# A change to a kernel

A Trainium2 kernel in raw Bass. Each change is traced through the code before it is run; then its result is given, and at the end why.

## The inputs

From the reference program:

~~~python
D_MODEL = 1024
BATCH = 1
SEQ = 1024
DEPTH = 1
CHUNK = 64
RNN_WIDTH = 1024
RNN_HEADS = 8
RNN_HEAD_DIM = RNN_WIDTH // RNN_HEADS
CONV_WIDTH = 4
LRU_C = 8.0
SGU_WIDTH = 1024
SGU_GROUPS = 8
SGU_GROUP_DIM = SGU_WIDTH // SGU_GROUPS
SGU_BLOCK = 2 * CHUNK
D_FF = 3 * D_MODEL
FFN_CONV_WIDTH = 3
N_BRANCHES = 2
N_MOD = 6
EPS = 1e-6
IN_COLS = 2 * RNN_WIDTH + 2 * SGU_WIDTH + N_BRANCHES * D_MODEL
kernel_name = "hybrid_rglru_sgu_convffn_block"
_drawn_inputs = setup_inputs
def setup_inputs(seed: int = 0) -> dict:
    key = jax.random.key(seed)
    ks = jax.random.split(key, 26)
    def nrm(k, shape, scale):
        return jax.random.normal(k, shape, jnp.float32) * scale
    a_c = jax.random.uniform(ks[12], (DEPTH, RNN_WIDTH), jnp.float32, 0.9, 0.999)
    s = a_c ** (1.0 / LRU_C)
    lru_lambda = jnp.log(s) - jnp.log1p(-s)
    return {
        "x": nrm(ks[0], (BATCH, SEQ, D_MODEL), 1.0),
        "c": nrm(ks[1], (BATCH, D_MODEL), 1.0),
        "w_ada": nrm(ks[2], (DEPTH, D_MODEL, N_MOD * D_MODEL), D_MODEL ** -0.5),
        "b_ada": nrm(ks[3], (DEPTH, N_MOD * D_MODEL), 0.02),
        "norm_mix_g": 1.0 + nrm(ks[4], (DEPTH, D_MODEL), 0.05),
        "w_in": nrm(ks[5], (DEPTH, D_MODEL, IN_COLS), D_MODEL ** -0.5),
        "rnn_conv_w": nrm(ks[6], (DEPTH, CONV_WIDTH, RNN_WIDTH), CONV_WIDTH ** -0.5),
        "rnn_conv_b": nrm(ks[7], (DEPTH, RNN_WIDTH), 0.02),
        "lru_w_a": nrm(ks[8], (DEPTH, RNN_HEADS, RNN_HEAD_DIM, RNN_HEAD_DIM), RNN_HEAD_DIM ** -0.5),
        "lru_b_a": nrm(ks[9], (DEPTH, RNN_WIDTH), 0.02),
        "lru_w_x": nrm(ks[10], (DEPTH, RNN_HEADS, RNN_HEAD_DIM, RNN_HEAD_DIM), RNN_HEAD_DIM ** -0.5),
        "lru_b_x": nrm(ks[11], (DEPTH, RNN_WIDTH), 0.02),
        "lru_lambda": lru_lambda,
        "sgu_ln_g": 1.0 + nrm(ks[13], (DEPTH, SGU_WIDTH), 0.05),
        "sgu_ln_b": nrm(ks[14], (DEPTH, SGU_WIDTH), 0.02),
        "sgu_w_s": nrm(ks[15], (DEPTH, SGU_GROUPS, SGU_BLOCK, SGU_BLOCK), SGU_BLOCK ** -0.5),
        "sgu_b_s": 1.0 + nrm(ks[16], (DEPTH, SGU_GROUPS, SGU_BLOCK), 0.1),
        "w_branch_a": nrm(ks[17], (DEPTH, RNN_WIDTH, D_MODEL), RNN_WIDTH ** -0.5),
        "w_branch_b": nrm(ks[18], (DEPTH, SGU_WIDTH, D_MODEL), SGU_WIDTH ** -0.5),
        "w_out": nrm(ks[19], (DEPTH, D_MODEL, D_MODEL), D_MODEL ** -0.5),
        "norm_ffn_g": 1.0 + nrm(ks[20], (DEPTH, D_MODEL), 0.05),
        "w_up": nrm(ks[21], (DEPTH, D_MODEL, 2 * D_FF), D_MODEL ** -0.5),
        "ffn_conv_w": nrm(ks[22], (DEPTH, FFN_CONV_WIDTH, 2 * D_FF), FFN_CONV_WIDTH ** -0.5),
        "ffn_conv_b": nrm(ks[23], (DEPTH, 2 * D_FF), 0.02),
        "w_down": nrm(ks[24], (DEPTH, D_FF, D_MODEL), D_FF ** -0.5),
        "norm_final_g": 1.0 + nrm(ks[25], (D_MODEL,), 0.05),
    }
def setup_inputs(seed=0):
    import zlib
    import numpy as np
    out = dict(_drawn_inputs(seed))
    spreads = {}
    factors = {'lru_b_a': 38.301,
     'lru_b_x': 8.0,
     'sgu_ln_g': 6.996,
     'sgu_ln_b': 28.588,
     'ffn_conv_b': 6.072,
     'rnn_conv_b': 3.577,
     'sgu_b_s': 3.564,
     'norm_ffn_g': 2.725}
    for name, (base, spread) in spreads.items():
        noise = np.random.default_rng([zlib.crc32(name.encode()), seed]).standard_normal(out[name].shape)
        drawn = base * np.exp(spread * noise) if base else spread * noise
        out[name] = __import__('jax').numpy.asarray(drawn.astype(out[name].dtype))
    for name, factor in factors.items():
        out[name] = (out[name] * factor).astype(out[name].dtype)
    return out
~~~

## The kernel

This version passes the check below. Parts that the changes do not touch are left out, as marked.

~~~python
from contextlib import ExitStack
import concourse.bass as bass
from concourse import mybir
F32 = mybir.dt.float32
F32R = mybir.dt.float32r
ALU = mybir.AluOpType
ACT = mybir.ActivationFunctionType
AX = mybir.AxisListType.X
P = 128
HALF = 512
EPS = 1e-6
LRU_C = 8.0
def build(nc, a, out):
    _, S, D = a["x"].shape
    KT = D // P
    NB = S // P
# ... lines 17 to 20 left out
    CW = a["rnn_conv_w"].shape[1]
# ... lines 22 to 31 left out
    for t, rows in enumerate(ROWS):
        at = 0
# ... lines 34 to 48 left out
    w_pa, w_pb, w_o = (tiles_of(x) for x in ("w_branch_a", "w_branch_b", "w_out"))
# ... lines 50 to 54 left out
    with ExitStack() as ctx:
        def sem(name):
            return ctx.enter_context(nc.semaphore(name))
        BASE = (nc.sbuf_base + 31) // 32 * 32
        KB = 1024
        TILE = 4 * S
        OFF = {}
        at = BASE
# ... lines 63 to 68 left out
        def place(name, shape, dt, region, offset=0):
            return nc.alloc_sbuf_tensor_at(name, [P] + shape, dt, offset=OFF[region] + offset)
        QUAD = 8 * HALF * 4
        KH = KT // 2
# ... lines 73 to 108 left out
        tg = [place(f"tg{i}", [S], F32, "T", (1 + i) * TILE) for i in range(2)]
# ... lines 110 to 115 left out
        ya_raw = [place("ya_raw0", [KH, S], F32, "H", 3 * QUAD), place("ya_raw1", [KH, S], F32, "Y")]
        yb_split = [place(f"yb_split{k}", [2, S], F32R, "Y", ((1 + k // 2) % 4) * QUAD + k % 2 * 2 * TILE) for k in range(KT)]
        merged_split = place("merged_split", [KT, 2, S], F32R, "H")
# ... lines 119 to 126 stand in the diff
                    [place(f"ada_ring{2 + i}", [D], F32, "H", 3 * QUAD + i * TILE) for i in range(2)]]
        ada_acc = [place("ada_acc0", [D], F32, "X", 7 * TILE), place("ada_acc1", [D], F32, "H", 3 * QUAD + 2 * TILE)]
        n22, n12 = (place(n, [KH, HALF], F32, "H", (i + 1) * QUAD) for i, n in enumerate(("n22", "n12")))
# ... lines 130 to 147 left out
        qf = place("qf", [S], F32, "H", QUAD)
        sqf = [place(f"sqf{i}", [HALF], F32, "H", QUAD + TILE + i * 4 * HALF) for i in range(4)]
        fin = place("fin", [KT, S], F32, "Y")
        otok = place("otok", [NB, D], F32, "Y", 8 * TILE)
# ... lines 152 to 172 left out
        rs = const("rs", [KT])
# ... lines 174 to 185 left out
        XSLOT = (1, 2, 3)
# ... lines 187 to 189 left out
        ps = [ctx.enter_context(nc.psum_tensor(f"ps{i}", [P, 2, HALF], F32)) for i in range(4)]
        def flat(t):
            return t[:, :, :].rearrange("p h t -> p (h t)")
# ... lines 193 to 201 left out
        rbc_kept, acc_ready, row_sum, row_ready, cols_ready, s1_ready, shift_ready = (
            sem(x) for x in ("rbc_kept", "acc_ready", "row_sum", "row_ready", "cols_ready", "s1_ready", "shift_ready"))
        tn_ready, norm_hi, norm_lo, spilled = sem("tn_ready"), sem("norm_hi"), sem("norm_lo"), sem("spilled")
        u_made, sum_hi, sum_lo = sem("u_made"), sem("sum_hi"), sem("sum_lo")
# ... lines 206 to 213 left out
        tg_ready, tg_spilled, tg_back = sem("tg_ready"), [sem(f"tg_spilled{i}") for i in range(2)], [sem(f"tg_back{i}") for i in range(2)]
# ... lines 215 to 220 left out
        yb_hi, yb_lo, ma_done, mb_done, mg_hi, mg_lo = (
            sem(x) for x in ("yb_hi", "yb_lo", "ma_done", "mb_done", "mg_hi", "mg_lo"))
        ring_landed, ring_used = [sem(f"ring_landed{s}") for s in range(2)], sem("ring_used")
# ... lines 224 to 228 left out
        ss_ready, ss_root, diag_ready, rbc_ready, nt_ready = (
            sem(x) for x in ("ss_ready", "ss_root", "diag_ready", "rbc_ready", "nt_ready"))
        dsh_ready, t_made = sem("dsh_ready"), sem("t_made")
# ... lines 232 to 236 left out
        tile_done, down_used, fin_ready, sqf_ready, qf_added = (
            sem(x) for x in ("tile_done", "down_used", "fin_ready", "sqf_ready", "qf_added"))
        o_psum, o_act, o_dve, stored = (sem(x) for x in ("o_psum", "o_act", "o_dve", "stored"))
        H = [slice(h * HALF, (h + 1) * HALF) for h in range(2)]
        HB = NB // 2
# ... lines 242 to 249 stand in the diff
        SEQ += [("M", 0)] + [("D", (KT // 2) * c + i) for c in range(len(CHUNKS)) for i in range(KT // 2)] + [("L", 0)]
        PLAIN = 2
        LATE = (PLAIN + 1, PLAIN + 3)
        ND = KT + KT * len(CHUNKS)
        assert CHUNKS[-1][1] == NP
        AT = {item: pos for pos, item in enumerate(SEQ)}
        BANKS = [(ps[2], ps[1]), (ps[0], ps[3])]
        V_BLOCK = {AT["G", 2 + b] if b < 6 else AT["ZU", b - 6]: b for b in range(NB)}
        ADA_AT = {AT["A", 1]: 0, AT["A", 2]: 1, AT["B", 0]: 2, AT["B", 1]: 3}
# ... lines 259 to 264 stand in the diff
            if item in (("U", 0), ("B", 3)):
                return ("A11", "A21", "A12", "A22")
# ... lines 267 to 271 left out
        first_op, n_ops, used_at, slot_of, loads, s_slots, block_unit = {}, 0, {}, [], {}, {}, {}
# ... lines 273 to 303 left out
        NB3, N3 = first_op["B", 3], first_op["O", 3]
# ... lines 305 to 321 left out
        def prev_unit(pos, kind, back=1):
            return SEQ[pos - back][1] if pos >= back and SEQ[pos - back][0] == kind else None
        def outputs_read(pos, tile):
# ... lines 325 to 333 left out
            if kind == "M":
                return down_used, KT - 1 + tile
# ... lines 336 to 344 stand in the diff
        gate_keep = nc.dram_tensor("gate_keep", (P, 2 * KT, S), F32, kind="Internal").ap()
        block = ctx.enter_context(nc.Block())
        @block.sync
        def _(sp):
# ... lines 349 to 360 left out
            def weights(pos, start=0, stop=4):
                kind, u = item = SEQ[pos]
                for name, slot, freed_by in loads[item][start:stop]:
                    if freed_by is not None:
                        sp.wait_ge(f_lo, freed_by + 1)
                    if kind in "ML":
                        i = int(name[1])
                        src = w_down[:, 2 * NP + (2 if kind == "L" else 0) + i % 2, i // 2 * HALF:(i // 2 + 1) * HALF]
                        dst = raw[slot][:, :, :].rearrange("p k c -> p (k c)")
                    elif kind == "D":
                        (k0, k1), m = CHUNKS[u // (KT // 2)], 2 * (u % (KT // 2)) + int(name[1]) - 1
                        src = w_down.rearrange("p (k t) c -> p t k c", t=2)[:, int(name[2]) - 1, k0:k1, m * P:(m + 1) * P]
                        dst = raw[slot][:, 0:k1 - k0, :]
                    else:
# ... lines 375 to 381 stand in the diff
            def load_block_diag(m):
                if m:
# ... lines 384 to 386 left out
            def spill_gate(g, s):
                sp.wait_ge(tg_ready, 2 * g + s + 1)
                place_of = int((g, s) == (0, 1)) if g < 2 else s
                sp.dma_start(gate_keep[:, 2 * g + s, :], tg[place_of][:, :]).then_inc(tg_spilled[place_of], 16)
            def gate_back(i):
                for s in range(2):
                    if i == 0:
                        sp.wait_ge(yb_ready, KT)
# ... lines 395 to 401 stand in the diff
                    if k >= 2:
                        sp.wait_ge(ring_used, KT * e + k - 1)
                    elif e == 0:
                        sp.wait_ge(yb_lo, KT)
                    elif e == 2:
                        sp.wait_ge(*used_at[first_op["B", 0] - 1])
                    else:
                        sp.wait_ge(ring_used, KT * e)
# ... lines 410 to 428 left out
            for pos in range(2, NF):
# ... lines 430 to 463 left out
                if SEQ[now] == ("ZU", 1):
                    sp.wait_ge(mixed_ready, NB)
# ... lines 466 to 468 left out
                if SEQ[now] == ("ZU", 3):
                    sp.wait_ge(*used_at[first_op["ZU", 3]])
                    sp.dma_start(ya_raw[1][:, :, :], ya_keep[:, KH:KT, :]).then_inc(kept_back[1], 16)
# ... lines 472 to 480 stand in the diff
                kind, n = PLACE_OF[part]
                if PER_PAIR[kind] * j + n > 1:
                    sp.wait_ge(part_out[kind], 16 * (PER_PAIR[kind] * j + n - 1))
                src = (part_b[hid_slot(2 * j)], part_t[hid_slot(2 * j + 1)], part_3[hid_slot(2 * j)])[kind]
                sp.dma_start(hid_keep[:, BLOCK_ORDER.index(part), :, j, :], src[:, :, :].bitcast(F32)).then_inc(part_out[kind], 16)
# ... lines 486 to 536 left out
        def _(pool):
# ... lines 538 to 542 left out
            def weight_sums(item, parts=(0, 1)):
                n0, at = first_op[item], s_slots[item]
                made = 4 * block_unit[item]
                a11, a21, a22, a12, s1 = (raw[at[x][0]][:, 0:depth[n0], :] for x in ("A11", "A21", "A22", "A12", "S1"))
                if 0 in parts:
                    if at["S1"][1] is not None:
                        pool.wait_ge(f_lo, at["S1"][1] + 1)
                    pool.wait_ge(at["A21"][1], at["A21"][2])
                    pool.wait_ge(at["A22"][1], at["A22"][2])
                    nc.gpsimd.tensor_tensor(s1, a21, a22, ALU.add).then_inc(s_made, 1)
                    pool.wait_ge(at["A11"][1], at["A11"][2])
                    pool.wait_ge(s_made, made + 1)
                    nc.gpsimd.tensor_tensor(a21, a11, a21, ALU.subtract).then_inc(s_made, 1)
                if 1 in parts:
                    pool.wait_ge(f_lo, n0 + 1)
                    pool.wait_ge(s_made, made + 2)
                    nc.gpsimd.tensor_tensor(a11, s1, a11, ALU.subtract).then_inc(s_made, 1)
                    pool.wait_ge(f_lo, n0 + 2)
                    pool.wait_ge(at["A12"][1], at["A12"][2])
                    pool.wait_ge(s_made, made + 3)
                    nc.gpsimd.tensor_tensor(s1, a12, a11, ALU.subtract).then_inc(s_made, 1)
            for pos in range(2, AT["A", 0]):
# ... lines 565 to 569 left out
                if SEQ[pos] == ("ZV", 0):
# ... lines 571 to 597 stand in the diff
                    pool.wait_ge(sum_lo, IN_LO + O_PARTS + 4)
                    nc.gpsimd.tensor_copy(qf[:, H[h]], sqf[i % 4][:, :]).then_inc(qf_added, 1)
                else:
                    pool.wait_ge(qf_added, i)
                    nc.gpsimd.tensor_tensor(qf[:, H[h]], qf[:, H[h]], sqf[i % 4][:, :], ALU.add).then_inc(qf_added, 1)
        @block.tensor
        def _(pe):
            PRODUCTS = ((0, 0), (0, 1), (1, 0))
            def token_sums(psum, h, q=q):
                for j in range(HB):
                    last = nc.tensor.matmul(psum[:, j:j + 1], q[:, h * HALF + j * P:h * HALF + (j + 1) * P],
                                            ones[:, 0:1], start=True, stop=True)
                last.then_inc(ss_ready, 1)
# ... lines 611 to 642 left out
            COLS = ps[3][:, 1, :]
# ... lines 644 to 698 left out
            def three(bank, left, lk, right, rk, first, last, onto=False):
                for w, x in PRODUCTS:
                    done = nc.tensor.matmul(bank, left[:, w, lk, :], right[:, x, rk, :],
# ... lines 702 to 710 stand in the diff
            def unit(pos, t_base=None, between=None, chunk=None):
                act_t, val_t = BANKS[pos % 2]
# ... lines 713 to 715 left out
                def t_ready(i):
                    if t_base is not None:
                        pe.wait_ge(sum_lo, t_base + i)
# ... lines 719 to 886 left out
                        branch_tile(s, k)
# ... lines 888 to 919 stand in the diff
                for k in range(KT):
# ... lines 921 to 951 left out
            def first_unit():
# ... lines 953 to 968 left out
                right = (b12, b22)
                for k, s in turns:
                    if s == 0:
                        pe.wait_ge(norm_lo, 2 * KT + k + 1)
                    done = three(BANKS[0][s][:, 1, :], wop[(NU + 2 * (k // KH) + s) % 4], k % KH, right[k // KH], k % KH,
                                 k == 0, k == KT - 1)
# ... lines 975 to 980 stand in the diff
                bank = BANKS[pos % 2][m % 2]
                if m < 2:
                    set_free(pos, m)
                else:
                    pe.wait_ge(down_used, m - 1)
# ... lines 986 to 995 left out
            def last_down(i):
                h, m = divmod(i, KT)
                n0 = first_op["L", 0]
                if i < 4:
                    if i % 2 == 0:
                        set_free(len(SEQ) - 1, i // 2)
                else:
                    pe.wait_ge(down_used, ND + i - 3)
                for kk in range(2):
                    n = n0 + 2 * (m // 4) + kk
                    ready(n)
                    pe.wait_ge(hid_lo, kk + 3)
                    x_of = hid[hid_slot(2 * NP + 2 + kk)]
                    for w, x in PRODUCTS:
                        done = nc.tensor.matmul(quarter[i % 4], wop[n % 4][:, w, m % 4, :], x_of[:, x, H[h]],
                                                start=(kk == 0 and w == 0 and x == 0), stop=(kk == 1 and w == 1))
                done.then_inc(tile_done, 1)
            first_unit()
            for pos in range(NF + 1, len(SEQ) - 1):
# ... lines 1015 to 1018 left out
                elif kind == "D":
                    unit(pos, chunk=u // (KT // 2))
                elif u >= PLAIN:
# ... lines 1022 to 1059 stand in the diff
            def hi(n):
                slot, landed, count = slot_of[n]
                act.wait_ge(landed, count)
                if n >= 4:
                    act.wait_ge(*used_at[n - 4])
                nc.scalar.activation(wop[n % 4][:, 0, 0:depth[n], :], raw[slot][:, 0:depth[n], :], ACT.Copy).then_inc(f_hi, 1)
            def snap(pos, i):
                act_t, val_t = BANKS[pos % 2]
# ... lines 1068 to 1070 left out
                dst, src = ((p1, val_t[:, 0, :]), (p5, act_t[:, 1, :]), (u2, val_t[:, 0, :]))[i]
# ... lines 1072 to 1283 left out
            for pos in range(2, AT["A", 0]):
# ... lines 1285 to 1288 left out
                for w in range(7):
# ... lines 1290 to 1331 left out
                    if m is not None and w == 4:
                        gate_pair(m, BANKS[(pos - 1) % 2])
                        decay(m, hi, n0 + 8)
                    if m is not None and w == 6:
# ... lines 1336 to 1346 stand in the diff
                for w in range(4):
                    if SEQ[pos] == ("A", 0):
# ... lines 1349 to 1353 left out
                            yb_high(k)
                    if kind == "B" and i and w == 2:
# ... lines 1356 to 1375 stand in the diff
                    act.wait_ge(q2_added, m)
                nc.scalar.activation(sq_o[:, :], xT[:, m, :], ACT.Square).then_inc(sq2_ready, 1)
            for i in range(3):
# ... lines 1379 to 1394 stand in the diff
            hi(N3 + 3)
            proj_square(5)
            def square(m, h, read, added, done):
                act.wait_ge(read, added)
                nc.scalar.activation(sq[:, H[h]], xT[:, m, H[h]], ACT.Square).then_inc(done, 1)
            def token_root(h, psum, count):
                act.wait_ge(ss_ready, count)
                nc.scalar.activation(rs[:, HB * h:HB * h + HB], psum[:, 0:HB], ACT.Sqrt, bias=epsc, scale=1.0 / D)\
                    .then_inc(ss_root, 1)
# ... lines 1404 to 1505 left out
            for pos in range(NF + PLAIN, len(SEQ) - 1):
# ... lines 1507 to 1517 left out
                for w in range(7):
# ... lines 1519 to 1553 left out
                    if w == 6 and kind == "U":
                        tap(u, 0, pos)
                        if u == PLAIN:
# ... lines 1557 to 1562 stand in the diff
                if i >= 4:
                    act.wait_ge(qf_added, i - 3)
                nc.scalar.activation(sqf[i % 4][:, :], xT[:, m, H[h]], ACT.Square).then_inc(sqf_ready, 1)
                nc.scalar.activation(fin[:, m, H[h]], xT[:, m, H[h]], ACT.Identity, scale=C("norm_final_g", m))\
                    .then_inc(fin_ready, 1)
# ... lines 1568 to 1574 stand in the diff
                finish(i)
# ... lines 1576 to 1588 stand in the diff
        def _(dve):
# ... lines 1590 to 1595 left out
            def step(ins):
                dve.wait_ge(vch, step_number(ins))
            def lo(n):
                dve.wait_ge(f_hi, n + 1)
                kd = depth[n]
                V.tensor_tensor(wop[n % 4][:, 1, 0:kd, :], raw[slot_of[n][0]][:, 0:kd, :], wop[n % 4][:, 0, 0:kd, :].bitcast(F32),
                                ALU.subtract).then_inc(f_lo, 1)
            def join(pos, i):
                act_t, val_t = BANKS[pos % 2]
# ... lines 1605 to 1649 left out
            def mod_pieces(p, ks):
                acc, mine = part_acc[p], [k for k in range(KT) if k not in PE_ROWS[p]]
                for k in ks:
# ... lines 1653 to 1655 left out
                    else:
                        ins = V.scalar_tensor_tensor(acc[:, :], ada_w[p][:, k, :], cact[:, k:k + 1], acc[:, :], ALU.mult, ALU.add)
# ... lines 1658 to 1865 left out
            def ada_piece(e, k):
# ... lines 1867 to 1872 left out
                else:
                    dve.wait_ge(ring_used, KT * e + k)
                    V.scalar_tensor_tensor(acc[:, :], w[:, :], cact[:, k:k + 1], acc[:, :], ALU.mult, ALU.add)\
                     .then_inc(ring_used, 1)
                if k == KT - 1:
                    dve.wait_ge(ring_used, KT * e + KT)
                    dve.sem_inc(ada_sum, 1)
            def mod_part(e, bank):
# ... lines 1881 to 1905 stand in the diff
                gate = gate_a if kind == "A" else gate_b
                for w in range(4):
                    if SEQ[pos] == ("A", 0):
# ... lines 1909 to 1929 left out
                    if w == 2:
                        gate(2 * i)
# ... lines 1932 to 1966 stand in the diff
            def rms_diag(h):
                dve.wait_ge(ss_root, 1 + h)
                step(inverse_root(h))
# ... lines 1970 to 1992 left out
            def proj_half(s, h):
# ... lines 1994 to 1998 left out
                V.scalar_tensor_tensor(xT[:, m, H[h]], ps[s][:, h, :], g1h[:, m:m + 1], xT[:, m, H[h]],
                                       ALU.mult, ALU.add).then_inc(x2_ready if h else x2_half, 1)
            for i in range(3):
                pos = AT["O", i]
                n0 = first_op["O", i]
                for w in range(7):
                    if w >= 4:
# ... lines 2006 to 2022 stand in the diff
                        proj_evict(pos, 0)
            proj_evict(AT["O", 2], 1)
# ... lines 2025 to 2264 left out
                    if w == 6 and kind == "D":
                        evict(pos, 0)
# ... lines 2267 to 2272 stand in the diff
                dve.wait_ge(tile_done, KT + i + 1)
                V.scalar_tensor_tensor(xT[:, m, H[h]], quarter[i % 4], mod[:, 5 * KT + m:5 * KT + m + 1],
# ... lines 2275 to 2292 stand in the diff
            dve.wait_ge(diag_ready, 4)
            for i in range(HB, NB):
# ... lines 2295 to 2309 left out
~~~

## The check

Each version is built for the chip and then run in the instruction-level simulator with its race detector on. The run must end, and the outputs must be finite and agree with the reference within bounds. A version can fail by a data race, a semaphore race, a deadlock, NaN or inf, wrong values, a read of memory that it has not written, or a refusal by the build. The simulator fills memory that was never written with NaN and refuses most reads of bytes that still belong to an earlier tile. The race detector takes semaphore waits and drains, with what follows from them, as order. Queue order serves between TensorE's matmuls and transposes, except in the row-tile case below; on another engine it does not order a compute instruction's write after an earlier compute instruction's read, whatever the distance. It also counts as data races, when nothing orders them, two engines on one PSUM bank and 32-partition quadrant, reads included; two matmuls from different row tiles of one tiling mode into one bank and quadrant; and two Pool instructions in which different Q7 cores both read or both write the same 16 partitions, the cores being counted from each operand's start partition. A wait on an engine's compute instruction covers its earlier compute instructions. Most reads of SBUF or PSUM bytes last written under another tensor's name are refused, padding included.

## Change 1, to the kernel above

~~~diff
--- before.py
+++ after.py
@@ -119,8 +119,7 @@
         xT = place("xT", [KT, S], F32, "X")
         mt = place("mt", [S], F32, "T", 3 * TILE)
         to1q, to2q, to3q, to4q = (quad(f"to{i + 1}q", "Y", at * QUAD) for i, at in enumerate((1, 2, 3, 0)))
-        to1w, to3w, to4w = (place(f"to{i}w", [KH, HALF], F32, "Y", at * QUAD + QUAD // 2) for i, at in ((1, 2), (3, 3), (4, 0)))
-        to2w = xT[:, 0:KH, 0:HALF]
+        to2_last = place("to2_last", [HALF], F32, "T", 3 * TILE)
         snap_o1, snap_o5 = (place(n, [HALF], F32, "T", 2 * TILE + i * 4 * HALF) for i, n in enumerate(("snap_o1", "snap_o5")))
         sq_o = place("sq_o", [S], F32, "T", TILE)
         ada_ring = [[place("ada_ring0", [D], F32, "X", 6 * TILE), place("ada_ring1", [D], F32, "T", 3 * TILE)],
@@ -242,8 +241,9 @@
         SEQ = [("G", 0), ("G", 1)] + [("R", m) for m in range(KT)] + [("ZV", i) for i in range(4)]
         SEQ += [("G", g) for g in range(2, KT)] + [(kind, i) for kind in ("ZU", "A", "B", "O") for i in range(4)]
         NF = len(SEQ)
-        IN_SUMS, IN_HI, IN_LO = 4, 2 + 2 * KH, 4
-        O_SUMS, O_PARTS = 3, 7
+        IN_HI, IN_LO = 2 + 2 * KH, 4
+        O_SUMS, O_PARTS = 4 * KH, 8
+        O_ORDER = ("t1", "t2", "t1_last", "t2_last", "t3", "t3_last", "t4", "t4_last")
         SEQ += [("U", u) for u in range(FT)]
         NP = FT // 2 - 2
         CHUNKS = [(c, c + DK) for c in range(0, NP, DK)]
@@ -259,6 +259,8 @@
         SUMS_AT = {AT["A", 2]: 0, AT["A", 3]: 1, AT["B", 1]: 2, AT["B", 3]: 3}
         def plain(item):
             return item[0] in "ABML" or item in (("G", 0), ("O", 3)) or item[0] == "U" and item[1] < PLAIN
+        def row_of(t):
+            return t // 2 + KH * (t % 2)
         def left_of(item):
             if item[0] in "ML":
                 return [f"D{i}" for i in range(4)]
@@ -336,9 +338,9 @@
             if kind == "D":
                 return down_used, KT + 2 * u + tile + 1
             return taps_done, 2 * u + tile + 1
-        def branch_end(kind, m):
-            n0 = first_op[kind, m // 2]
-            return used_at[n0 + (2 + m % 2 if (kind, m // 2) == ("B", 3) else 2 * (m % 2) + 1)]
+        def branch_end(kind, t):
+            n0 = first_op[kind, t // 2]
+            return used_at[n0 + (2 + t % 2 if (kind, t // 2) == ("B", 3) else 2 * (t % 2) + 1)]
         x_keep = nc.dram_tensor("x_keep", (P, KT, S), F32, kind="Internal").ap()
         ya_keep = nc.dram_tensor("ya_keep", (P, KT, S), F32, kind="Internal").ap()
         hid_keep = nc.dram_tensor("hid_keep", (P, 7, 2, FT // 2, HALF), F32, kind="Internal").ap()
@@ -375,7 +377,7 @@
                         row, half = int(name[1]) - 1, int(name[2]) - 1
                         w, c0 = {"R": (w_in, row * D + u * P), "ZU": (w_in, 2 * D + (2 * u + row) * P),
                                  "ZV": (w_in, 3 * D + (2 * u + row) * P), "G": (w_in, 4 * D + (2 * (u if u > 1 else name[0] == "B") + row) * P),
-                                 "A": (w_pa, (2 * u + row) * P), "B": (w_pb, (2 * u + row) * P),
+                                 "A": (w_pa, (u + KH * row) * P), "B": (w_pb, (u + KH * row) * P),
                                  "O": (w_o, (2 * u + row) * P), "U": (w_up, (u + row * FT) * P)}[kind]
                         src, dst = w[:, KH * half:KH * half + KH, c0:c0 + P], raw[slot][:, :, :]
                     sp.dma_start(dst, src).then_inc(raw_land[slot], 16)
@@ -395,7 +397,7 @@
                         sp.wait_ge(tg_spilled[s], 16 * (7 if s else 9))
                     else:
                         sp.wait_ge(ma_done if i <= 4 else mb_done, 2 * (i - 1) % KT + s + 1)
-                    sp.dma_start(tg[s][:, :], gate_keep[:, 2 * i + s, :]).then_inc(tg_back[s], 16)
+                    sp.dma_start(tg[s][:, :], gate_keep[:, KT * (i // KH) + i % KH + KH * s, :]).then_inc(tg_back[s], 16)
             def ada_pieces(e, start, stop):
                 ring = ada_ring[e // 2]
                 for k in range(start, stop):
@@ -472,9 +474,8 @@
                 if SEQ[now] == ("O", 0):
                     sp.wait_ge(spilled, 16)
                     sp.wait_ge(mg_lo, KT)
-                    sp.wait_ge(u_made, IN_SUMS + 5)
-                    sp.wait_ge(sum_lo, IN_LO + 5)
-                    for i, ks in enumerate((slice(0, 2), slice(2, KH), slice(KH, KT))):
+                    for i, (ks, part) in enumerate(((slice(0, 2), "t3"), (slice(2, KH), "t3_last"), (slice(KH, KT), "t4_last"))):
+                        sp.wait_ge(sum_lo, IN_LO + O_ORDER.index(part) + 1)
                         sp.dma_start(xT[:, ks, :], x_keep[:, ks, :]).then_inc(x_landed[i], 16)
             def part_to_dram(j, part):
                 sp.wait_ge(*lo_made(j, part))
@@ -571,27 +572,12 @@
                     pool.wait_ge(ws_landed, 16)
                     nc.gpsimd.affine_select(out=ws_raw[:, :, :], in_=ws_raw[:, :, :], compare_op=ALU.is_ge, fill=0.0, base=0,
                                             pattern=[[0, G], [-1, P]], channel_multiplier=1).then_inc(ws_masked, 1)
-            def merged_sum(dst, left, right):
-                nc.gpsimd.tensor_tensor(dst, left, right, ALU.subtract).then_inc(u_made, 1)
-            weight_sums(("O", 0), (0,))
-            pool.wait_ge(*used_at[NB3 + 1])
-            pool.wait_ge(mb_done, KH)
-            merged_sum(to1w[:, 0:2, :], xT[:, 0:2, H[1]], xT[:, 0:2, H[0]])
-            merged_sum(to1w[:, 2:KH, :], xT[:, 2:KH, H[1]], xT[:, 2:KH, H[0]])
-            weight_sums(("O", 0), (1,))
-            pool.wait_ge(*used_at[NB3 + 3])
-            pool.wait_ge(mb_done, KT - 1)
-            merged_sum(to3w[:, 0:3, :], xT[:, KH:KT - 1, H[1]], xT[:, 0:3, H[1]])
-            pool.wait_ge(mb_done, KT)
-            merged_sum(to3w[:, 3:KH, :], xT[:, KT - 1:KT, H[1]], xT[:, 3:KH, H[1]])
-            pool.wait_ge(t_made, 3)
-            merged_sum(to4w[:, :, :], xT[:, KH:KT, H[0]], to2w)
-            weight_sums(("O", 1))
-            weight_sums(("O", 2))
+            for i in range(3):
+                weight_sums(("O", i))
             for pos in range(NF + PLAIN, len(SEQ) - 1):
                 if SEQ[pos][0] != "M":
                     weight_sums(SEQ[pos])
-            for i in range(2 * KT):
+            for i in range(2 * KT - 1):
                 h = i // KT
                 pool.wait_ge(sqf_ready, i + 1)
                 if i % KT == 0:
@@ -702,9 +688,11 @@
                                             start=(first and w == 0 and x == 0), stop=(last and w == 1),
                                             skip_group_check=onto)
                 return done
-            def product7(bank, n, right, onto=False):
+            def product7(bank, n, right, onto=False, row_ready=None):
                 ready(n)
                 for k in range(depth[n]):
+                    if row_ready is not None and k in row_ready:
+                        pe.wait_ge(*row_ready[k])
                     done = three(bank, wop[n % 4], k, right, k, not onto and k == 0, k == depth[n] - 1, onto)
                 done.then_inc(used, 1)
             UP_BLOCKS = (b11, t1q, t2q, b22, t3q, b21, t4q)
@@ -888,32 +876,30 @@
             last_branch(AT["B", 3])
             def merged_block(row, column):
                 return merged_split[:, row * KH:row * KH + KH, :, H[column]].rearrange("p k x t -> p x k t")
+            def part_ready(part):
+                return sum_lo, IN_LO + O_ORDER.index(part) + 1
             def proj_unit(pos):
                 act_t, val_t = BANKS[pos % 2]
                 i, n0, snaps = SEQ[pos][1], first_op[SEQ[pos]], 3 * block_unit[SEQ[pos]]
+                rows = [None] * 7
+                if i == 0:
+                    rows = [{0: (mg_lo, KT - 3), KH - 1: (mg_lo, KT - 1)}]
+                    rows += [{0: part_ready(t), KH - 1: part_ready(f"{t}_last")} for t in ("t1", "t2")]
+                    rows += [{0: (mg_lo, KT)}, {0: part_ready("t3"), KH - 1: part_ready("t3_last")}, None,
+                             {0: part_ready("t4_last")}]
                 set_free(pos, 1)
-                product7(val_t[:, 0, :], n0, merged_block(0, 0))
+                product7(val_t[:, 0, :], n0, merged_block(0, 0), False, rows[0])
                 set_free(pos, 0)
-                if i == 0:
-                    pe.wait_ge(sum_lo, IN_LO + 3)
-                product7(act_t[:, 1, :], n0 + 1, to1q)
+                product7(act_t[:, 1, :], n0 + 1, to1q, False, rows[1])
                 pe.wait_ge(snapped, snaps + 1)
-                if i == 0:
-                    pe.wait_ge(sum_lo, IN_LO + 5)
-                product7(val_t[:, 0, :], n0 + 2, to2q, True)
+                product7(val_t[:, 0, :], n0 + 2, to2q, True, rows[2])
                 pe.wait_ge(snapped, snaps + 2)
-                if i == 0:
-                    pe.wait_ge(mg_lo, KT)
-                product7(act_t[:, 1, :], n0 + 3, merged_block(1, 1), True)
+                product7(act_t[:, 1, :], n0 + 3, merged_block(1, 1), True, rows[3])
                 pe.wait_ge(snapped, snaps + 3)
-                if i == 0:
-                    pe.wait_ge(sum_lo, IN_LO + 6)
-                product7(val_t[:, 0, :], n0 + 4, to3q, True)
+                product7(val_t[:, 0, :], n0 + 4, to3q, True, rows[4])
                 product7(act_t[:, 0, :], n0 + 5, merged_block(1, 0))
                 pe.wait_ge(joined, snaps + 2)
-                if i == 0:
-                    pe.wait_ge(sum_lo, IN_LO + 7)
-                product7(val_t[:, 0, :], n0 + 6, to4q, True)
+                product7(val_t[:, 0, :], n0 + 6, to4q, True, rows[6])
             for i in range(3):
                 proj_unit(AT["O", i])
             def proj_half(s, h, middle=None, later=None):
@@ -975,6 +961,7 @@
                     if k in (KH - 1, KT - 1):
                         done.then_inc(used, 1)
             LB, OB = BANKS[(len(SEQ) - 1) % 2], BANKS[len(SEQ) % 2]
+            OUT_BANK = (OB[0], OB[1], LB[0], OB[0], OB[1], LB[0], LB[1], OB[0])
             quarter = [LB[0][:, 0, :], LB[0][:, 1, :], LB[1][:, 0, :], LB[1][:, 1, :]]
             def middle_down(m, pos):
                 n0 = first_op["M", 0]
@@ -1022,38 +1009,40 @@
                     unit(pos, t_base=IN_LO + O_PARTS if u == PLAIN else None)
                 else:
                     second_unit(pos)
-            def out_block(i, upto=KT, start=0):
-                psum = OB[i % 2]
-                if i >= 2 and start == 0:
-                    pe.wait_ge(o_act, i - 1)
-                    pe.wait_ge(o_dve, i - 1)
-                for m in range(start, upto):
-                    if i % HB == 0 or i % HB == 1:
+            def out_block(i):
+                psum = OUT_BANK[i]
+                if i == 0:
+                    pe.wait_ge(ss_root, 3)
+                elif i == 2:
+                    pe.wait_ge(down_used, ND + 2 * KT - 2)
+                elif i == 6:
+                    pe.wait_ge(ss_root, 4)
+                elif i > 2:
+                    freed = i - OUT_BANK[:i][::-1].index(psum)
+                    pe.wait_ge(o_act, freed)
+                    pe.wait_ge(o_dve, freed)
+                for m in range(KT):
+                    if i % HB == 0:
                         pe.wait_ge(fin_ready, KT * (i // HB) + m + 1)
                     last = nc.tensor.transpose(blocks(psum)[:, m, :], fin[:, m, i * P:(i + 1) * P], ident[:, :])
-                if upto == KT:
-                    last.then_inc(o_psum, 1)
+                last.then_inc(o_psum, 1)
             for i in range(KT + 4):
                 last_down(i)
             pe.wait_ge(qf_added, KT)
             pe.wait_ge(down_used, ND)
             token_sums(OB[0][:, 0, :], 0, qf)
             last_down(KT + 4)
-            pe.wait_ge(ss_root, 3)
             out_block(0)
             out_block(1)
-            last_down(KT + 5)
-            last_down(KT + 6)
+            for i in range(KT + 5, 2 * KT):
+                last_down(i)
             out_block(2)
             out_block(3)
-            last_down(KT + 7)
-            out_block(4)
             pe.wait_ge(down_used, ND + 2 * KT)
             pe.wait_ge(qf_added, 2 * KT)
-            token_sums(quarter[0], 1, qf)
-            out_block(5)
-            out_block(6)
-            out_block(7)
+            token_sums(LB[1][:, 0, :], 1, qf)
+            for i in range(HB, NB):
+                out_block(i)
         @block.scalar
         def _(act):
             epsc = eps_t[:, 0:1]
@@ -1336,11 +1325,13 @@
                         hi(n0 + 9)
                     if w == 6 and kind != "R":
                         OUT[kind](pos, 0)
-            def merged_high(k):
-                act.wait_ge(mb_done, k + 1)
-                if k >= 6:
+            def merged_high(t):
+                act.wait_ge(mb_done, t + 1)
+                if row_of(t) == KT - 2:
+                    act.wait_ge(ring_used, 4 * KT)
+                if row_of(t) == KT - 1:
                     act.wait_ge(mod_ready, 4)
-                nc.scalar.activation(merged_split[:, k, 0, :], xT[:, k, :], ACT.Copy).then_inc(mg_hi, 1)
+                nc.scalar.activation(merged_split[:, row_of(t), 0, :], xT[:, row_of(t), :], ACT.Copy).then_inc(mg_hi, 1)
             for pos in range(AT["A", 0], AT["B", 3]):
                 kind, i = SEQ[pos]
                 n0 = first_op[kind, i]
@@ -1356,20 +1347,29 @@
                         merged_high(2 * i - 2)
                         merged_high(2 * i - 1)
                     hi(n0 + w + 3)
-            def to_high(dst, src, sums, n):
-                act.wait_ge(sums, n)
-                nc.scalar.activation(dst, src, ACT.Copy).then_inc(sum_hi, 1)
+            to_of = {"t1": (to1q[:, :, 0:KH - 1, :], xT[:, 0:KH - 1, H[0]]), "t1_last": (to1q[:, :, KH - 1, :], xT[:, KH - 1, H[0]]),
+                     "t2": (to2q[:, :, 0:KH - 1, :], xT[:, KH:KT - 1, H[1]]), "t2_last": (to2q[:, :, KH - 1, :], to2_last[:, :]),
+                     "t3": (to3q[:, :, 0:KH - 1, :], xT[:, 0:KH - 1, H[1]]), "t3_last": (to3q[:, :, KH - 1, :], xT[:, KH - 1, H[1]]),
+                     "t4": (to4q[:, :, 0:KH - 1, :], xT[:, KH:KT - 1, H[0]]), "t4_last": (to4q[:, :, KH - 1, :], xT[:, KT - 1, H[0]])}
+            to_sum = {"t1_last": O_SUMS - 3, "t2_last": O_SUMS - 2, "t3_last": O_SUMS - 1, "t4_last": O_SUMS}
+            def to_high(part):
+                dst, src = to_of[part]
+                act.wait_ge(t_made, to_sum[part] if part in to_sum else O_SUMS - 4)
+                if part in ("t1", "t2"):
+                    act.wait_ge(*used_at[NB3 + 1])
+                if part in ("t3", "t4"):
+                    act.wait_ge(*used_at[NB3 + 3])
+                nc.scalar.activation(dst[:, 0], src, ACT.Copy).then_inc(sum_hi, 1)
             hi(NB3 + 3)
             merged_high(4)
             merged_high(5)
             hi(NB3 + 4)
             hi(NB3 + 5)
-            to_high(to1q[:, 0, 0:2, :], to1w[:, 0:2, :], u_made, IN_SUMS + 1)
-            to_high(to2q[:, 0, 0:2, :], to2w[:, 0:2, :], t_made, 1)
-            to_high(to1q[:, 0, 2:KH, :], to1w[:, 2:KH, :], u_made, IN_SUMS + 2)
+            to_high("t1")
+            to_high("t2")
             hi(NB3 + 6)
             merged_high(6)
-            to_high(to2q[:, 0, 2, :], to2w[:, 2, :], t_made, 2)
+            to_high("t1_last")
             def proj_square(m):
                 act.wait_ge(x2_ready, m + 1)
                 if m:
@@ -1379,16 +1379,20 @@
                 pos = AT["O", i]
                 n0 = first_op["O", i]
                 for w in range(7):
+                    if i == 0 and w == 1:
+                        hi(n0 + 3)
+                        to_high("t2_last")
+                        merged_high(7)
                     if w in (1, 2, 3):
                         snap(pos, w - 1)
                     if i == 0 and w == 1:
-                        to_high(to2q[:, 0, 3, :], to2w[:, 3, :], t_made, 3)
-                        merged_high(7)
+                        to_high("t3")
+                        to_high("t3_last")
                     if i == 0 and w == 3:
-                        to_high(to3q[:, 0, :, :], to3w[:, :, :], u_made, IN_SUMS + 4)
-                    if i == 0 and w == 5:
-                        to_high(to4q[:, 0, :, :], to4w[:, :, :], u_made, IN_SUMS + 5)
-                    hi(n0 + w + 3)
+                        to_high("t4")
+                        to_high("t4_last")
+                    if i or w:
+                        hi(n0 + w + 3)
                     if i and w in (0, 1):
                         proj_square(2 * i - 2 + w)
             proj_square(4)
@@ -1557,6 +1561,7 @@
                             part_high(j, "t2")
             hi(n_ops - 1)
             LB, OB = BANKS[(len(SEQ) - 1) % 2], BANKS[len(SEQ) % 2]
+            OUT_BANK = (OB[0], OB[1], LB[0], OB[0], OB[1], LB[0], LB[1], OB[0])
             def finish(i):
                 h, m = divmod(i, KT)
                 act.wait_ge(down_used, ND + i + 1)
@@ -1568,7 +1573,7 @@
             def out_half(i):
                 act.wait_ge(o_psum, i + 1)
                 act.wait_ge(diag_ready, 3 + i // HB)
-                nc.scalar.activation(otok[:, i, H[0]], OB[i % 2][:, 0, :], ACT.Identity, scale=rs[:, i:i + 1])\
+                nc.scalar.activation(otok[:, i, H[0]], OUT_BANK[i][:, 0, :], ACT.Identity, scale=rs[:, i:i + 1])\
                     .then_inc(o_act, 1)
             root_table()
             for i in range(KT + 4):
@@ -1576,13 +1581,12 @@
             token_root(0, OB[0][:, 0, :], 3)
             finish(KT + 4)
             out_half(0)
-            finish(KT + 5)
             out_half(1)
-            finish(KT + 6)
+            for i in range(KT + 5, 2 * KT):
+                finish(i)
             out_half(2)
-            finish(KT + 7)
             out_half(3)
-            token_root(1, LB[0][:, 0, :], 4)
+            token_root(1, LB[1][:, 0, :], 4)
             for i in range(HB, NB):
                 out_half(i)
         @block.vector
@@ -1881,25 +1885,39 @@
                 dve.wait_ge(ada_psum, e + 1)
                 V.tensor_tensor(mod[:, (e + 2) * KT:(e + 3) * KT], bank[:, 0, 0:KT], C("b_ada", (e + 2) * KT, KT), ALU.add)\
                  .then_inc(mod_ready, 1)
-            def gate_a(m):
-                dve.wait_ge(*branch_end("A", m))
-                dve.wait_ge(tg_back[m % 2], 16 * (m // 2 + 1))
+            def gate_a(t):
+                m = row_of(t)
+                dve.wait_ge(*branch_end("A", t))
+                dve.wait_ge(tg_back[t % 2], 16 * (t // 2 + 1))
                 dve.wait_ge(yb_lo, m + 1)
-                V.scalar_tensor_tensor(xT[:, m, :], tg[m % 2][:, :], 1.0, flat(BANKS[AT["A", m // 2] % 2][m % 2]),
+                V.scalar_tensor_tensor(xT[:, m, :], tg[t % 2][:, :], 1.0, flat(BANKS[AT["A", t // 2] % 2][t % 2]),
                                        ALU.add, ALU.mult).then_inc(ma_done, 1)
-            def gate_b(m):
-                dve.wait_ge(*branch_end("B", m))
-                dve.wait_ge(tg_back[m % 2], 16 * (KT // 2 + m // 2 + 1))
-                if m:
-                    dve.wait_ge(mb_done, m)
-                step(V.scalar_tensor_tensor(mt[:, :], tg[m % 2][:, :], 1.0, flat(BANKS[AT["B", m // 2] % 2][m % 2]),
+            def gate_b(t):
+                m = row_of(t)
+                dve.wait_ge(*branch_end("B", t))
+                dve.wait_ge(tg_back[t % 2], 16 * (KT // 2 + t // 2 + 1))
+                if t:
+                    dve.wait_ge(mb_done, t)
+                step(V.scalar_tensor_tensor(mt[:, :], tg[t % 2][:, :], 1.0, flat(BANKS[AT["B", t // 2] % 2][t % 2]),
                                             ALU.add, ALU.mult))
-                dve.wait_ge(ma_done, m + 1)
+                dve.wait_ge(ma_done, t + 1)
                 V.tensor_tensor(xT[:, m, :], xT[:, m, :], mt[:, :], ALU.add).then_inc(mb_done, 1)
-            def merged_low(k):
-                dve.wait_ge(mg_hi, k + 1)
-                V.tensor_tensor(merged_split[:, k, 1, :], xT[:, k, :], merged_split[:, k, 0, :].bitcast(F32),
-                                ALU.subtract).then_inc(mg_lo, 1)
+            def merged_low(t):
+                dve.wait_ge(mg_hi, t + 1)
+                V.tensor_tensor(merged_split[:, row_of(t), 1, :], xT[:, row_of(t), :],
+                                merged_split[:, row_of(t), 0, :].bitcast(F32), ALU.subtract).then_inc(mg_lo, 1)
+            def merged_sum(dst, left, right):
+                V.tensor_tensor(dst, left, right, ALU.subtract).then_inc(t_made, 1)
+            def pair_sums(k):
+                upper, lower = xT[:, k, :], xT[:, KH + k, :]
+                dve.wait_ge(mg_lo, 2 * k + 2)
+                merged_sum(upper[:, H[0]], upper[:, H[1]], upper[:, H[0]])
+                dve.wait_ge(t_made, 4 * k + 1)
+                merged_sum(upper[:, H[1]], lower[:, H[1]], upper[:, H[1]])
+                dve.wait_ge(t_made, 4 * k + 2)
+                merged_sum(lower[:, H[1]], lower[:, H[1]], upper[:, H[0]])
+                dve.wait_ge(t_made, 4 * k + 3)
+                merged_sum(lower[:, H[0]], lower[:, H[0]], lower[:, H[1]])
             for pos in range(AT["A", 0], AT["B", 3]):
                 kind, i = SEQ[pos]
                 n0 = first_op[kind, i]
@@ -1932,35 +1950,40 @@
                     if kind == "B" and i and w == 2:
                         merged_low(2 * i - 2)
                         merged_low(2 * i - 1)
-            def to2_part(*ks):
-                part = slice(ks[0], ks[-1] + 1)
-                dve.wait_ge(u_made, IN_SUMS + (1 if ks[-1] < 2 else 2))
-                dve.wait_ge(mb_done, KH + ks[-1] + 1)
-                V.tensor_tensor(to2w[:, part, :], xT[:, KH + ks[0]:KH + ks[-1] + 1, H[1]], to1w[:, part, :], ALU.subtract)\
-                 .then_inc(t_made, 1)
-            def to_low(dst, src, high, n):
-                dve.wait_ge(sum_hi, IN_HI + n)
-                V.tensor_tensor(dst, src, high.bitcast(F32), ALU.subtract).then_inc(sum_lo, 1)
+                    if kind == "B" and i and w == 3:
+                        pair_sums(i - 1)
+            to_of = {"t1": (to1q[:, :, 0:KH - 1, :], xT[:, 0:KH - 1, H[0]]), "t1_last": (to1q[:, :, KH - 1, :], xT[:, KH - 1, H[0]]),
+                     "t2": (to2q[:, :, 0:KH - 1, :], xT[:, KH:KT - 1, H[1]]), "t2_last": (to2q[:, :, KH - 1, :], to2_last[:, :]),
+                     "t3": (to3q[:, :, 0:KH - 1, :], xT[:, 0:KH - 1, H[1]]), "t3_last": (to3q[:, :, KH - 1, :], xT[:, KH - 1, H[1]]),
+                     "t4": (to4q[:, :, 0:KH - 1, :], xT[:, KH:KT - 1, H[0]]), "t4_last": (to4q[:, :, KH - 1, :], xT[:, KT - 1, H[0]])}
+            def to_low(part):
+                dst, src = to_of[part]
+                dve.wait_ge(sum_hi, IN_HI + O_ORDER.index(part) + 1)
+                V.tensor_tensor(dst[:, 1], src, dst[:, 0].bitcast(F32), ALU.subtract).then_inc(sum_lo, 1)
             gate_b(5)
             lo(NB3 + 3)
             merged_low(4)
             merged_low(5)
+            pair_sums(2)
             lo(NB3 + 4)
             lo(NB3 + 5)
             mod_part(3, BANKS[(AT["B", 3] - 1) % 2][0])
-            to2_part(0, 1)
-            to_low(to1q[:, 1, 0:2, :], to1w[:, 0:2, :], to1q[:, 0, 0:2, :], 1)
-            dve.wait_ge(sum_lo, IN_LO + 1)
-            to_low(to2q[:, 1, 0:2, :], to2w[:, 0:2, :], to2q[:, 0, 0:2, :], 2)
-            to_low(to1q[:, 1, 2:KH, :], to1w[:, 2:KH, :], to1q[:, 0, 2:KH, :], 3)
+            to_low("t1")
+            to_low("t2")
             gate_b(6)
-            to2_part(2)
             lo(NB3 + 6)
+            merged_low(6)
+            dve.wait_ge(mg_lo, KT - 1)
+            merged_sum(xT[:, KH - 1, H[0]], xT[:, KH - 1, H[1]], xT[:, KH - 1, H[0]])
             gate_b(7)
-            to2_part(3)
-            to_low(to2q[:, 1, 2, :], to2w[:, 2, :], to2q[:, 0, 2, :], 4)
-            to_low(to2q[:, 1, 3, :], to2w[:, 3, :], to2q[:, 0, 3, :], 5)
-            merged_low(6)
+            dve.wait_ge(mb_done, KT)
+            dve.wait_ge(t_made, O_SUMS - 3)
+            merged_sum(to2_last[:, :], xT[:, KT - 1, H[1]], xT[:, KH - 1, H[0]])
+            to_low("t1_last")
+            lo(NB3 + 7)
+            to_low("t2_last")
+            merged_sum(xT[:, KH - 1, H[1]], xT[:, KT - 1, H[1]], xT[:, KH - 1, H[1]])
+            merged_low(7)
             def inverse_root(h):
                 part = rs[:, HB * h:HB * h + HB]
                 return V.reciprocal(part, part)
@@ -2006,17 +2029,21 @@
                         join(pos, w - 4)
                     if i and w == 0:
                         proj_evict(pos - 1, 1)
-                    if i == 0 and w == 3:
-                        to_low(to3q[:, 1, :, :], to3w[:, :, :], to3q[:, 0, :, :], 6)
-                    if i == 0 and w == 5:
-                        to_low(to4q[:, 1, :, :], to4w[:, :, :], to4q[:, 0, :, :], 7)
-                    lo(n0 + w + 3)
-                    if i == 0 and w == 0:
-                        merged_low(7)
+                    if i or w:
+                        lo(n0 + w + 3)
                     if i == 0 and w == 1:
+                        to_low("t3")
+                        to_low("t3_last")
+                        dve.wait_ge(mg_lo, KT)
+                        dve.wait_ge(t_made, O_SUMS - 2)
+                        merged_sum(xT[:, KT - 1, H[0]], xT[:, KT - 1, H[0]], to2_last[:, :])
+                    if i == 0 and w == 2:
                         dve.wait_ge(mod_ready, 4)
                         V.tensor_scalar(g1h[:, :], mod[:, 2 * KT:3 * KT], 0.5, None, ALU.mult)
                         step(modulation(s2, 4, "norm_ffn_g"))
+                    if i == 0 and w == 3:
+                        to_low("t4")
+                        to_low("t4_last")
                     if i and w in (0, 1):
                         add_square(2 * i - 2 + w)
                     if w == 6:
@@ -2267,6 +2294,7 @@
             evict(len(SEQ) - 2, 1)
             lo(n_ops - 1)
             LB, OB = BANKS[(len(SEQ) - 1) % 2], BANKS[len(SEQ) % 2]
+            OUT_BANK = (OB[0], OB[1], LB[0], OB[0], OB[1], LB[0], LB[1], OB[0])
             quarter = [LB[0][:, 0, :], LB[0][:, 1, :], LB[1][:, 0, :], LB[1][:, 1, :]]
             def last_evict(i):
                 h, m = divmod(i, KT)
@@ -2275,18 +2303,20 @@
                                        xT[:, m, H[h]], ALU.mult, ALU.add).then_inc(down_used, 1)
             def out_half(i):
                 dve.wait_ge(o_psum, i + 1)
-                V.tensor_scalar(otok[:, i, H[1]], OB[i % 2][:, 1, :], rs[:, i:i + 1], None, ALU.mult).then_inc(o_dve, 1)
+                V.tensor_scalar(otok[:, i, H[1]], OUT_BANK[i][:, 1, :], rs[:, i:i + 1], None, ALU.mult).then_inc(o_dve, 1)
             for i in range(KT + 5):
                 last_evict(i)
             dve.wait_ge(ss_root, 3)
             inverse_root(0).then_inc(diag_ready, 1)
             dve.wait_ge(diag_ready, 3)
             out_half(0)
-            last_evict(KT + 5)
             out_half(1)
-            last_evict(KT + 6)
+            for i in range(KT + 5, 2 * KT):
+                last_evict(i)
             out_half(2)
-            last_evict(KT + 7)
+            dve.wait_ge(sqf_ready, 2 * KT)
+            dve.wait_ge(qf_added, 2 * KT - 1)
+            V.tensor_tensor(qf[:, H[1]], qf[:, H[1]], sqf[(2 * KT - 1) % 4][:, :], ALU.add).then_inc(qf_added, 1)
             out_half(3)
             dve.wait_ge(ss_root, 4)
             inverse_root(1).then_inc(diag_ready, 1)
~~~

### Trace

1. Hunks in order.
- Allocations: to1w, to3w, to4w and to2w go; `to2_last` (2 KiB) takes T+3·TILE, shared with mt and ada_ring1.
- Constants: O_SUMS is 16, O_PARTS 8, IN_SUMS is gone, O_ORDER is new.
- `row_of`, `branch_end`: A/B tiles are visited as rows 0,4,1,5,2,6,3,7.
- SP: A/B weight columns, the gate_keep index, and the x_keep reload waits.
- Pool: merged sums leave; the qf loop makes 15 trips.
- PE: `product7` takes per-row waits; `proj_unit`, `out_block` and the tail order change.
- ACT: merged_high, to_high, the O loop and the tail.
- DVE: gates, pair_sums, to_low, the O loop, the tail and one new qf add.

2. Tile permutation. Weights use `(u + KH * row) * P`: u=2, row=1 gives column tile 6, and `row_of(5)` = 2+4 = 6. gate_back uses `KT * (i // KH) + i % KH + KH * s`: i=0 gives 0 and 4, i=3 gives 3 and 7, i=4 gives 8 and 12, i=7 gives 11 and 15. Spills write 2g+s, with B in 8..15. Does the load of tile 4 (g=2, place 0) precede its spill? At i=0 the SP waits `16 * 9` on place 0 for s=0, then 16·7 on place 1; the first covers tile 4 and the two cover everything later. The ma_done and mb_done counts remain in visit order, and tg slot t%2 matches.

3. Early write of xT row 6. gate_a(5) now writes X+6·TILE, where ada_ring0 lives, one tile sooner. By the pattern around gate_b(5), placed just before lo(NB3+3), it falls at the start of A3, whereas ada e=1 is assigned to A2. Its k=7 piece waits ring_used 15 and then 16, so the k=6 read of ring0 is ordered before later DVE work. The exact place of the pieces is in left-out lines. Row 7 (ada_acc0) is still visit 7. The raw yb rows are guarded by `dve.wait_ge(yb_lo, m + 1)`, with m the real row.

4. merged_split rows. Row r occupies H+2r·TILE. Row 6 is 12..14 TILE, which is ada_ring2 and ada_ring3; row 7 covers ada_acc1. Visit 5 waits `ring_used, 4 * KT` = 32, reached by e=3, k=7. Visit 7 waits mod_ready 4. Row 4, written at visit 1, lies at 8..10 TILE, and the ring in H was already allowed once A's last product was used.

5. In-place sums. pair_sums(k) waits mg_lo 2k+2, so both splits have read rows k and k+4. Then H0 upper = B12−B11 = T1; upper H1 = B22−B12 = T3; lower H1 = B22−T1 = T2; lower H0 = B21−T2 = T4. These are the formulas of the removed Pool code and, for T2, of the removed `to2_part` on the DVE. The overwrites of an operand that the previous sum read wait t_made 4k+1 and 4k+2; t_made 4k+3 orders the last sum's read of T2 after its write. Three calls give 12 = O_SUMS−4.

6. The last pair. After merged_low(6) and mg_lo 7, sum 13 writes xT[3,H0]. After gate_b(7) and mb_done 8, sum 14 writes to2_last. mt on the same bytes was last read by the add that raised mb_done to 8, so that write-after-read is closed. Sum 15 overwrites xT[3,H1], which sum 13 read; t_made 13 was waited. Does merged_low(7), coming afterwards, see altered data? It reads row 7 only; row 7 changes first in sum 16, which waits mg_lo 8 and t_made 14. The map to_sum gives 13, 14, 15, 16.

7. Parts into Y. t1 and t2 go to quads 1 and 2, holding yb_split k 0..3. B3 runs A11, A21, A12, A22, so used_at[NB3+1] frees them. t3 and t4 wait NB3+3. The `_last` parts follow on the same ACT stream. to_low waits sum_hi, which carries the ACT waits, so the DVE source reads and target writes are ordered. Both streams issue t1, t2, t1_last, t2_last, t3, t3_last, t4, t4_last, matching O_ORDER. Shapes are [P,3,512] or [P,512], F32 sources and F32R targets in SBUF, legal for both engines.

8. PE rows in O0. Block (0,0) rows 0..2 are visits 0,2,4, so mg_lo 5 suffices; row 3 is visit 6, needing 7. T1..T3 wait for the part and then its last at k=3; T4 waits t4_last. Block (1,1) waits mg_lo 8, covering the later (1,0).

9. Deadlock in O0? ACT: hi(n0+3), t2_last, merged_high(7), snap 0, t3, t3_last, hi(n0+4). DVE: sum 14, t1_last low, lo(n0+3), t2_last low, sum 15, merged_low(7), lo(n0+4), t3 lows, sum 16. to_high t1_last precedes hi(n0+3); hi(n0+3) precedes DVE's lo(n0+3); sum 15 precedes merged_low(7). There is no crossing. At w=3 hi(n0+6) needs PE op n0+2, which needs only t2_last. Pool weight_sums(O0) needs f_lo n0+1 and n0+2, both made earlier.

10. SP now holds until sum_lo 12 at DVE's w=3. Could it be withholding weights? Before w=4 only O0 products are split, and the passing version's SP wait on mg_lo 8 already came after lo(n0+3), whose S4 operand needs all four O0 loads. So those had been issued. The reload of rows 0:2, 2:4, 4:8 follows t3, t3_last, t4_last, the final readers.

11. Tail banks. Block 2 writes LB[0], quarters 0 and 1, last used by i=12 and 13: `ND + 2 * KT - 2` = ND+14 counts evictions 0..13. Block 3 on OB[0] gets freed=1, block 4 gets 2, block 5 on LB[0] gets 3, block 7 on OB[0] gets 4. Block 6 on LB[1] waits ss_root 4, after ACT has read the second token sums there. Those sums wait down_used ND+16, so both LB[1] quarters are evicted. Block 1 needs no fin wait: PE already waited fin_ready 8 in block 0.

12. Tail order. DVE: evict 0..12, halves 0,1, evict 13..15, half 2, qf add, half 3. PE: down 0..12, blocks 0,1, down 13..15, blocks 2,3, sums. ACT: finish 0..12, halves 0,1, finish 13..15, halves 2,3, root. Finish 15 waits qf_added 12; Pool reaches 15. DVE waits sqf_ready 16 and qf_added 15, adds sqf[3], and makes 16, after which PE's wait on 16 is met. The single late incrementer follows the Pool's last one through a wait, so the semaphore is not raced.

13. Hidden lines may use the renamed counters (u_made, O_SUMS, sum_hi offsets). Printed users, such as `IN_LO + O_PARTS`, move with the constants: 8 parts and 16 sums really occur.

14. Forecast: a pass. No fault was met. The riskiest new access is to2_last over mt, closed by `dve.wait_ge(mb_done, KT)`; next are xT row 6 over ada_ring0, which rests partly on unseen placement, and merged_split row 6 over the ring, closed by ring_used 32.

Verdict before the run: it passes the check (chance of passing: 84 in 100).

### Result

The version passed the check.

## Why change 1 passed

A near version failed with a data race:

~~~text
RaceCondition: Single-core race (core 0)
READ(xT_119) without proper synchronization with prior op WRITE(xT_119) which is DVE instruction #609, but this READ is only synchronized with DVE instructions through #608.
Prior Instruction I-15220 : DVE TensorTensor wait:S[ma_done]>=8 out=[dt.float32@xT_119_set+7168:[[8192, 128], [1, 1024]]] in=[dt.float32@xT_119_set+7168:[[8192, 128], [1, 1024]], dt.float32@mt_120_set:[[1024, 128], [1, 1024]]] op=AluOpType.add  update:S[mb_done]++1
[cut]
~~~

From that version to this one:

~~~diff
--- before.py
+++ after.py
@@ -1977,4 +1977,5 @@
             merged_sum(xT[:, KH - 1, H[0]], xT[:, KH - 1, H[1]], xT[:, KH - 1, H[0]])
             gate_b(7)
+            dve.wait_ge(mb_done, KT)
             dve.wait_ge(t_made, O_SUMS - 3)
             merged_sum(to2_last[:, :], xT[:, KT - 1, H[1]], xT[:, KH - 1, H[0]])
~~~

The riskiest place is the hand-over on the DVE from `gate_b(7)` to the fourteenth sum. `gate_b(7)` ends with an add that writes `xT[:, 7, :]`, reads `mt` and raises `mb_done` to 8. The next sum, `merged_sum(to2_last[:, :], xT[:, KT - 1, H[1]], xT[:, KH - 1, H[0]])`, reads half of that row. It also writes `to2_last`, which sits on the bytes of `mt`. `dve.wait_ge(mb_done, KT)` orders both accesses.

The near version lacks only that line. Its message names the prior write I-15220, an add with `ma_done>=8` that updates `mb_done` and writes `xT_119_set+7168`, which is row 7. The read is covered only through #608, not #609. The text of the reader is cut; the fourteenth sum is the likely one. The wait `t_made, O_SUMS - 3` covers the DVE's compute only up to sum 13, which was issued before `gate_b(7)`.

The rule comes from the message, and the Trainium skill's Vector engine page agrees: the DRAIN after an operation does not make a same-engine read-after-write safe. The other order holds too: `pair_sums` chains its in-place sums by `t_made`, and waits `mg_lo` before the first.

On a chip. No chip run of this version is shown, and a pass in the simulator leaves that open.

The trace in hindsight. Step 6 decided it: it named `mb_done` 8, but closed with it only the write of `to2_last` over `mt`. The pair that the near version's message reports, the read of row 7 after its write, was not spelled out.

One false step. Step 9 says product n0+2 "needs only t2_last". It also waits `snapped, snaps + 1` and `part_ready("t2")`; snap 0 is issued at w = 1, so its conclusion stands.

Steps 3, 10 and 13 rested in part on left-out lines: where the ada pieces fall, which weight operands are loaded, and other users of the renamed counters. Step 4 did not show what last used rows 4 and 5 of `merged_split`. The pass settles these for the simulator only.

To carry over. When in-place sums move onto the engine that writes their inputs, check that for each sum a wait or an explicit drain covers the latest write to every operand, and the last read of any bytes that its output reuses, because queue order on the DVE does not give either.
